# A change to a kernel

A Trainium2 kernel in Tile. Each change is traced through the code before it is run; then its result is given, and at the end why.

## The reference

~~~python
import jax, jax.numpy as jnp
from jax import lax
import numpy as np
D_MODEL = 1024
BATCH = 1
SEQ = 1024
DEPTH = 2
N_MIXERS = 2
N_ATTN_LAYERS = (DEPTH + 1) // 2
N_POOL_LAYERS = DEPTH // 2
GRID_W = 64
EPS = 1e-6
HEAD_DIM = 64
N_HEADS = D_MODEL // HEAD_DIM
N_KV_HEADS = 4
GQA_GROUP = N_HEADS // N_KV_HEADS
Q_BLOCK = 128
ROPE_THETA = 10000.0
ROPE_PAIRS = HEAD_DIM // 4
QKV_DIM = (N_HEADS + 2 * N_KV_HEADS) * HEAD_DIM
POOL_WINDOWS = (2, 4, 8, 16)
N_POOL_GROUPS = len(POOL_WINDOWS)
POOL_GROUP_W = D_MODEL // N_POOL_GROUPS
MEM_LEN = 256
X_HEADS = 4
X_HEAD_DIM = D_MODEL // X_HEADS
D_FF = 2816
CONV_W = 3
kernel_name = "hybrid_axial_gqa_pool_encoder"
def rmsnorm(x, gain):
    x32 = x.astype(jnp.float32)
    y = x32 * lax.rsqrt(jnp.mean(x32 * x32, axis=-1, keepdims=True) + EPS)
    return (y * gain.astype(jnp.float32)).astype(x.dtype)
def axial_rope_tables(seq_len):
    n_rows = seq_len // GRID_W
    row = jnp.repeat(jnp.arange(n_rows, dtype=jnp.float32), GRID_W)
    col = jnp.tile(jnp.arange(GRID_W, dtype=jnp.float32), n_rows)
    inv_freq = ROPE_THETA ** (-jnp.arange(ROPE_PAIRS, dtype=jnp.float32) / ROPE_PAIRS)
    ang = jnp.stack([row[:, None] * inv_freq, col[:, None] * inv_freq], axis=1)
    return jnp.cos(ang), jnp.sin(ang)
def apply_axial_rope(x, cos, sin):
    b, s, h, d = x.shape
    xs = x.astype(jnp.float32).reshape(b, s, h, 2, 2, ROPE_PAIRS)
    x1, x2 = xs[..., 0, :], xs[..., 1, :]
    c = cos[None, :, None]
    sn = sin[None, :, None]
    out = jnp.stack([x1 * c - x2 * sn, x2 * c + x1 * sn], axis=-2)
    return out.reshape(b, s, h, d).astype(x.dtype)
def axial_gqa_attention(h, w_qkv, q_gain, k_gain, w_o):
    b, s, _ = h.shape
    qkv = h @ w_qkv
    q_end = N_HEADS * HEAD_DIM
    k_end = q_end + N_KV_HEADS * HEAD_DIM
    q = qkv[..., :q_end].reshape(b, s, N_HEADS, HEAD_DIM)
    k = qkv[..., q_end:k_end].reshape(b, s, N_KV_HEADS, HEAD_DIM)
    v = qkv[..., k_end:].reshape(b, s, N_KV_HEADS, HEAD_DIM)
    q = rmsnorm(q, q_gain)
    k = rmsnorm(k, k_gain)
    cos, sin = axial_rope_tables(s)
    q = apply_axial_rope(q, cos, sin) * (HEAD_DIM ** -0.5)
    k = apply_axial_rope(k, cos, sin)
    n_blk = s // Q_BLOCK
    qb = q.reshape(b, n_blk, Q_BLOCK, N_KV_HEADS, GQA_GROUP, HEAD_DIM).transpose(1, 0, 3, 4, 2, 5)
    kt = k.transpose(0, 2, 1, 3)
    vt = v.transpose(0, 2, 1, 3)
    def attend_block(q_blk):
        scores = jnp.einsum('bkgqd,bksd->bkgqs', q_blk, kt).astype(jnp.float32)
        p = jax.nn.softmax(scores, axis=-1).astype(vt.dtype)
        return jnp.einsum('bkgqs,bksd->bkgqd', p, vt)
    o = lax.map(attend_block, qb)
    o = o.transpose(1, 0, 4, 2, 3, 5).reshape(b, s, N_HEADS * HEAD_DIM)
    return o @ w_o
def multiscale_pool_mixer(h, w_grp, scale):
    b, s, d = h.shape
    hg = h.astype(jnp.float32).reshape(b, s, N_POOL_GROUPS, POOL_GROUP_W)
    csum = jnp.concatenate(
        [jnp.zeros((b, 1, N_POOL_GROUPS, POOL_GROUP_W), jnp.float32), jnp.cumsum(hg, axis=1)], axis=1)
    t = jnp.arange(s)[:, None]
    win = jnp.array(POOL_WINDOWS, dtype=jnp.int32)[None, :]
    lo = jnp.clip(t - win // 2, 0, s)
    hi = jnp.clip(t + win - win // 2, 0, s)
    s_hi = jnp.take_along_axis(csum, hi[None, :, :, None], axis=1)
    s_lo = jnp.take_along_axis(csum, lo[None, :, :, None], axis=1)
    count = (hi - lo).astype(jnp.float32)[None, :, :, None]
    mixed = (s_hi - s_lo) / count - hg
    y = jnp.einsum('bsgc,gcd->bsgd', mixed, w_grp.astype(jnp.float32)).reshape(b, s, d)
    return (y * scale.astype(jnp.float32)).astype(h.dtype)
def memory_cross_attention(h, mem_n, w_q, w_kv, w_o):
    b, s, _ = h.shape
    m = mem_n.shape[1]
    q = (h @ w_q).reshape(b, s, X_HEADS, X_HEAD_DIM) * (X_HEAD_DIM ** -0.5)
    kv = mem_n @ w_kv
    k = kv[..., :D_MODEL].reshape(b, m, X_HEADS, X_HEAD_DIM)
    v = kv[..., D_MODEL:].reshape(b, m, X_HEADS, X_HEAD_DIM)
    scores = jnp.einsum('bshd,bmhd->bhsm', q, k).astype(jnp.float32)
    p = jax.nn.softmax(scores, axis=-1).astype(v.dtype)
    o = jnp.einsum('bhsm,bmhd->bshd', p, v).reshape(b, s, D_MODEL)
    return o @ w_o
def conv_gated_ffn(h, w_up, conv_w, conv_b, w_down):
    u = h @ w_up
    up = jnp.pad(u, ((0, 0), (1, 1), (0, 0)))
    u = up[:, :-2] * conv_w[0] + up[:, 1:-1] * conv_w[1] + up[:, 2:] * conv_w[2] + conv_b
    gate, val = u[..., :D_FF], u[..., D_FF:]
    return (jax.nn.silu(gate) * val) @ w_down
def setup_inputs(seed: int = 0) -> dict:
    key = jax.random.key(seed)
    ks = jax.random.split(key, 24)
    f32 = jnp.float32
    def nrm(k, shape, scale):
        return jax.random.normal(k, shape, f32) * scale
    def gain(k, shape):
        return 1.0 + 0.05 * jax.random.normal(k, shape, f32)
    na, nb = N_ATTN_LAYERS, N_POOL_LAYERS
    return {
        "x": nrm(ks[0], (BATCH, SEQ, D_MODEL), 1.0),
        "mem": nrm(ks[1], (BATCH, MEM_LEN, D_MODEL), 1.0),
        "attn_norm": gain(ks[2], (na, D_MODEL)),
        "attn_w_qkv": nrm(ks[3], (na, D_MODEL, QKV_DIM), D_MODEL ** -0.5),
        "attn_q_gain": gain(ks[4], (na, HEAD_DIM)),
        "attn_k_gain": gain(ks[5], (na, HEAD_DIM)),
        "attn_w_o": nrm(ks[6], (na, N_HEADS * HEAD_DIM, D_MODEL), (N_HEADS * HEAD_DIM) ** -0.5),
        "pool_norm": gain(ks[7], (nb, D_MODEL)),
        "pool_w": nrm(ks[8], (nb, N_POOL_GROUPS, POOL_GROUP_W, POOL_GROUP_W), POOL_GROUP_W ** -0.5),
        "pool_scale": gain(ks[9], (nb, D_MODEL)),
        "xattn_norm": gain(ks[10], (DEPTH, D_MODEL)),
        "mem_norm": gain(ks[11], (DEPTH, D_MODEL)),
        "xattn_w_q": nrm(ks[12], (DEPTH, D_MODEL, D_MODEL), D_MODEL ** -0.5),
        "xattn_w_kv": nrm(ks[13], (DEPTH, D_MODEL, 2 * D_MODEL), D_MODEL ** -0.5),
        "xattn_w_o": nrm(ks[14], (DEPTH, D_MODEL, D_MODEL), D_MODEL ** -0.5),
        "ffn_norm": gain(ks[15], (DEPTH, D_MODEL)),
        "ffn_w_up": nrm(ks[16], (DEPTH, D_MODEL, 2 * D_FF), D_MODEL ** -0.5),
        "ffn_conv_w": nrm(ks[17], (DEPTH, CONV_W, 2 * D_FF), CONV_W ** -0.5),
        "ffn_conv_b": nrm(ks[18], (DEPTH, 2 * D_FF), 0.02),
        "ffn_w_down": nrm(ks[19], (DEPTH, D_FF, D_MODEL), D_FF ** -0.5),
        "final_norm": gain(ks[20], (D_MODEL,)),
    }
def reference(x, mem, attn_norm, attn_w_qkv, attn_q_gain, attn_k_gain, attn_w_o,
              pool_norm, pool_w, pool_scale,
              xattn_norm, mem_norm, xattn_w_q, xattn_w_kv, xattn_w_o,
              ffn_norm, ffn_w_up, ffn_conv_w, ffn_conv_b, ffn_w_down,
              final_norm):
    ia = 0
    ib = 0
    for i in range(DEPTH):
        if i % N_MIXERS == 0:
            x = x + axial_gqa_attention(rmsnorm(x, attn_norm[ia]), attn_w_qkv[ia],
                                        attn_q_gain[ia], attn_k_gain[ia], attn_w_o[ia])
            ia += 1
        else:
            x = x + multiscale_pool_mixer(rmsnorm(x, pool_norm[ib]), pool_w[ib], pool_scale[ib])
            ib += 1
        x = x + memory_cross_attention(rmsnorm(x, xattn_norm[i]), rmsnorm(mem, mem_norm[i]),
                                       xattn_w_q[i], xattn_w_kv[i], xattn_w_o[i])
        x = x + conv_gated_ffn(rmsnorm(x, ffn_norm[i]), ffn_w_up[i], ffn_conv_w[i],
                               ffn_conv_b[i], ffn_w_down[i])
    return rmsnorm(x, final_norm)
_drawn_inputs = setup_inputs
def setup_inputs(seed=0):
    import zlib
    import numpy as np
    out = dict(_drawn_inputs(seed))
    spreads = {}
    factors = {'attn_norm': 8.0,
     'attn_q_gain': 8.0,
     'attn_k_gain': 8.0,
     'xattn_norm': 7.677,
     'mem_norm': 5.33,
     'ffn_conv_b': 9.59,
     'pool_norm': 3.791,
     'pool_scale': 3.934,
     'ffn_norm': 3.691}
    for name, (base, spread) in spreads.items():
        noise = np.random.default_rng([zlib.crc32(name.encode()), seed]).standard_normal(out[name].shape)
        drawn = base * np.exp(spread * noise) if base else spread * noise
        out[name] = __import__('jax').numpy.asarray(drawn.astype(out[name].dtype))
    for name, factor in factors.items():
        out[name] = (out[name] * factor).astype(out[name].dtype)
    return out
~~~

## The kernel

This version passes the check below. Parts that the changes do not touch are left out, as marked.

~~~python
from contextlib import ExitStack
from functools import partial
import numpy as np
import concourse.bass as bass
import concourse.tile as tile
from concourse import mybir
from concourse.masks import make_identity
F32 = mybir.dt.float32
F32R = mybir.dt.float32r
AF = mybir.ActivationFunctionType
OP = mybir.AluOpType
AX = mybir.AxisListType
P = 128
D = 1024
S = 1024
NT = S // P
NK = D // P
# ... lines 18 to 21 left out
NKV = 4
# ... lines 23 to 26 left out
XH = 4
XHD = D // XH
FF = 2816
NF = FF // P
PAD = 8
PIECE = P - 2 * PAD
NPIECE = -(-S // PIECE)
LAST = S - (NPIECE - 1) * PIECE
# ... lines 35 to 48 left out
def band_table():
    t = np.arange(S)
    parts = []
    for w in WINDOWS:
        lo, hi = np.clip(t - w // 2, 0, S), np.clip(t + w - w // 2, 0, S)
        inside = (t[:, None] >= lo[None, :]) & (t[:, None] < hi[None, :])
        b = inside / (hi - lo)[None, :].astype(np.float64) - np.eye(S)
        first, last = np.zeros((P, PIECE)), np.zeros((P, LAST))
# ... lines 57 to 59 left out
    return np.ascontiguousarray(np.concatenate(parts, axis=1).astype(np.float32))
def skewed(n, *stages):
    for step in range(n + max(lag for lag, _ in stages)):
        for lag, stage in stages:
            if 0 <= step - lag < n:
                stage(step - lag)
class Slots:
    def __init__(self, tiles):
        self.tiles = tiles
        self.freed = {(i, h): 0 for i in range(len(tiles)) for h in range(2)}
        self.clock = 0
    def whole(self):
        return [i for i in range(len(self.tiles)) if (i, 0) in self.freed and (i, 1) in self.freed]
    def get(self):
        i = min(self.whole(), key=lambda i: max(self.freed[i, 0], self.freed[i, 1]))
        del self.freed[i, 0], self.freed[i, 1]
        return i
    def put(self, *slots):
        self.put_half(*((i, h) for i in slots for h in range(2)))
    def get_half(self):
        h = min(self.freed, key=lambda h: (self.freed[h], (h[0], 1 - h[1]) in self.freed))
        del self.freed[h]
        return h
    def put_half(self, *hs):
        self.clock += 1
        for h in hs:
            self.freed[h] = self.clock
    def v(self, i, a):
# ... lines 88 to 99 stand in the diff
    def norm(self, t):
        x = self.X[t]
        self.nc.vector.scalar_tensor_tensor(x, x, self.r.pop(t), self.gain, op0=OP.mult, op1=OP.mult)
    def turn(self, t):
        self.ps[t] = [self.kn.psB() for _ in range(2)]
        for b in range(NK):
            self.nc.tensor.transpose(self.ps[t][b // 4][:, b % 4 * P:(b % 4 + 1) * P],
                                     self.X[t][:, b * P:(b + 1) * P], self.kn.ident)
    def parts(self, name, t):
        if name not in self.H:
            self.H[name] = [self.R.get(), self.R.get()]
        return (self.R.v(s, 4)[:, :, t // 2 * P:(t // 2 + 1) * P] for s in self.H[name])
    def keep(self, name, t, src):
        self.kn.hi_lo(*self.parts(name, t), src.rearrange("p (a b) -> p a b", a=4))
    def late(self, name, t):
        lo, hi = self.LO, self.HI
        src = {"T2": self.X[t][:, hi], "T3": self.X[t][:, lo], "T4": self.X[t - 1][:, hi]}[name]
        self.keep(name, t, src)
    def sub(self, e, out, p, q):
        e.tensor_tensor(out=out, in0=p, in1=q, op=OP.subtract)
    def take1(self, t):
        nc, ps, lo, hi = self.nc, self.ps[t], self.LO, self.HI
        x, y = self.X[t - t % 2], self.X[t]
        nc.scalar.copy(y[:, lo], ps[0])
        if t % 2:
            self.sub(nc.vector, x[:, lo], ps[0], x[:, lo])
            self.sub(nc.vector, y[:, hi], ps[1], x[:, lo])
            self.sub(nc.vector, y[:, lo], ps[1], y[:, lo])
    def take2(self, t):
        nc, ps, lo, hi = self.nc, self.ps.pop(t), self.LO, self.HI
        x, y = self.X[t - t % 2], self.X[t]
        if t % 2 == 0:
            nc.scalar.copy(y[:, hi], ps[1])
            self.keep("B11", t, ps[0])
            self.keep("B21", t, ps[1])
        else:
            self.keep("T1", t, x[:, lo])
            self.keep("B22", t, ps[1])
            if t < 4:
                self.fourth(nc.gpsimd, t)
# ... lines 140 to 224 stand in the diff
            u = turns.get(i)
            if u is not None:
                self.turn(u)
            extras.get(i, lambda: None)()
            add(n, t)
            if n:
                self.rows(t)
            if u is not None:
                self.take1(u)
            if n:
# ... lines 235 to 291 stand in the diff
        pool = lambda name, **k: ctx.enter_context(tc.tile_pool(name=name, bufs=1, **k))
        self.cst = pool("cst")
        self.rp = pool("rslots")
        self.fp = pool("fp")
        self.st = pool("st")
        self.R = Slots([self.rp.tile([P, 2048], F32R, name=f"R{i}") for i in range(N_SLOTS)])
        nc = self.nc
        self.ident = self.cst.tile([P, P], F32, name="ident")
        make_identity(nc, self.ident)
        self.mh = self.cst.tile([P, 8], F32, name="mh")
        nc.vector.memset(self.mh, -0.5)
    def psA(self):
        return self.ps.tile([P, 1024], F32, name="pA", bufs=self.banks[0])
    def psB(self):
        return self.ps.tile([P, 512], F32, name="pB", bufs=self.banks[1])
    def psum(self, name, *banks):
        self.banks = banks
        self.ps = self.tc.tile_pool(name=name, bufs=1, space=bass.MemoryType.PSUM, reuse_waits="tile")
        return self.ps
    def scr(self):
# ... lines 312 to 317 stand in the diff
            nc.scalar.activation(hi, src, AF.Copy)
            nc.vector.tensor_tensor(out=lo, in0=src, in1=hi.bitcast(F32), op=OP.subtract)
        else:
            nc.scalar.activation(hi, src, AF.Copy, scale=scale)
            nc.vector.scalar_tensor_tensor(lo, src, scale, hi.bitcast(F32), op0=OP.mult, op1=OP.subtract)
    def load_w(self, hi, lo, src, a):
        rv = self.scr().rearrange("p (a b) -> p a b", a=a)
        self.nc.sync.dma_start(out=rv, in_=src)
        self.hi_lo(hi, lo, rv)
    def load_piece(self, w, c0, slots):
        src = w[:, c0:c0 + 256].rearrange("(k p) n -> p k n", p=P)
        h, l = (self.R_(s).rearrange("p (a b) -> p a b", a=8) for s in slots)
        for g in range(2):
            self.load_w(h[:, 4 * g:4 * g + 4], l[:, 4 * g:4 * g + 4], src[:, 4 * g:4 * g + 4, :], 4)
    def stage_piece(self, w, c0, slots, gs=(0, 1)):
        src = w[:, c0:c0 + 256].rearrange("(k p) n -> p k n", p=P)
        h, l = (self.R_(s).rearrange("p (a b) -> p a b", a=8) for s in slots)
        parts = []
        for g in gs:
            raw = self.scr().rearrange("p (a b) -> p a b", a=4)
            self.nc.sync.dma_start(out=raw, in_=src[:, 4 * g:4 * g + 4, :])
            parts.append(lambda raw=raw, g=g: self.hi_lo(h[:, 4 * g:4 * g + 4], l[:, 4 * g:4 * g + 4], raw))
# ... lines 340 to 342 left out
    def load_rows(self, w, n):
        slots = [self.R.get() for _ in range(4)]
        src = w[:, n * 512:(n + 1) * 512].rearrange("(k p) n -> p k n", p=P)
# ... lines 346 to 379 left out
    def mm3(self, out, ah, al, bh, bl, start, stop, more=False):
        mm = partial(self.nc.tensor.matmul, skip_group_check=more)
        mm(out, ah, bh, start=start, stop=False)
        mm(out, ah, bl, start=False, stop=False)
        mm(out, al, bh, start=False, stop=stop)
    def put_T(self, slots, t):
        def put(g, p):
            h, l = (self.R.v(s, 4)[:, :, (t % 4) * P:(t % 4 + 1) * P] for s in slots[2 * g:2 * g + 2])
            self.hi_lo(h, l, p)
# ... lines 389 to 392 left out
    def project(self, w, lhs, X, norm, free, ahead):
        ws = None
        go = []
        for n in range(2):
            ws = self.load_rows(w, n)
            def gemm(t):
# ... lines 399 to 408 left out
            def turn(t):
                if t == NT - 1:
                    go[0]()
                norm[1](t)
            skewed(NT, (0, gemm), *([(1, turn)] if n else []))
            self.R.put(*ws)
    def norm_into(self, X, gain):
        hT, hs = [], {}
        def first(t):
            hs[t] = self.scr()
            self.normed(X[t], gain, hs[t])
        def second(t):
# ... lines 421 to 424 left out
    def attention(self):
        nc, R, a, tc = self.nc, self.R, self.a, self.tc
# ... lines 427 to 431 left out
        Q, prs, OT, sums = {}, {}, [], {}
# ... lines 433 to 456 left out
        with tc.tile_pool(name="qk", bufs=1, reuse_waits="tile") as qk, self.psum("psq", 1, 6) as self.ps:
# ... lines 458 to 538 left out
            def load(i):
                hs[i] = self.scr()
                nc.sync.dma_start(out=hs[i], in_=xin[i * P:(i + 1) * P, :])
# ... lines 542 to 571 left out
            def split(i):
                turned[i] = split_k(turned[i], kst[i % 2]) if i < NT else split_q(turned[i])
            def turn(i):
                if i < NT:
                    turn_k(turned.pop(i), i)
                    if i == NT - 1:
                        R.put_half(*kst)
                else:
                    half, g, t = items[i]
                    turn_q(turned.pop(i), t, Q[g, half])
# ... lines 582 to 625 left out
        self.ps = self.ctx.enter_context(self.psum("ps", 2, 4))
        with tc.tile_pool(name="at", bufs=1, reuse_waits="tile") as at:
            PT = [[at.tile([P, 2048], F32R, name=f"PT{i}{j}") for j in range(2)] for i in range(2)]
            def parts(u):
                return (x.rearrange("p (a b) -> p a b", a=8) for x in PT[u // 2 % 2])
# ... lines 631 to 663 left out
        nc, R = self.nc, self.R
# ... lines 665 to 670 left out
            def put(g, p, t=t):
                hi, lo = (R.v(s, 8)[:, 4 * g:4 * g + 4, t * P:(t + 1) * P] for s in mT)
                self.hi_lo(hi, lo, p)
# ... lines 674 to 676 left out
        nc, R = self.nc, self.R
# ... lines 678 to 705 left out
    def cross_q(self, qT, c, half, ws, hT, ms=(0, 1)):
        R = self.R
# ... lines 708 to 718 left out
    def cross(self, i, hT, qT, ws):
        nc, R = self.nc, self.R
# ... lines 721 to 737 left out
        def scores(t):
# ... lines 739 to 749 left out
            p3 = pr.rearrange("p (h m) -> p h m", h=XH)
# ... lines 751 to 759 left out
        def turn(t):
            if t < 2:
                PT[t] = [R.get() for _ in range(4)]
            self.transposed(prs.pop(t), self.put_T(PT[t % 2], t // 2))
        def values(half, ms):
# ... lines 765 to 768 left out
            for m in ms:
                p = self.psB()
                cols = slice(m * P, (m + 1) * P)
                for k in range(2):
                    bh, bl = self.blk(pt, (m // 2) * 2 + k, slice(0, 512))
# ... lines 774 to 795 left out
    def conv_table(self, i):
# ... lines 797 to 801 left out
        def turn():
            cp = self.psB()[:, :4 * 2 * NF].rearrange("p (j f) -> p j f", j=4)
            for j in range(4):
                nc.tensor.transpose(cp[:, j, :], c3[:, j, :], self.ident[:2 * NF, :2 * NF])
            self.cv = self.cst.tile([P, 4, 2 * NF], F32, name="conv")
            nc.vector.tensor_copy(self.cv, cp)
        return turn
    def ffn(self, i, w, lhs, X, free, late):
        nc, R, a = self.nc, self.R, self.a
        Xd = self.tc.dram_tile([S, D], F32, name=f"Xd{i}")
        U = Seven(self, a["ffn_w_up"][i], lambda f: (f * P, (NF + f) * P), X, Xd, self.bcast(a["ffn_norm"][i]))
        def gemm(n, t):
# ... lines 814 to 816 left out
        def add(n, t):
            x = X[t][:, n * 512:(n + 1) * 512]
            nc.vector.tensor_tensor(out=x, in0=ps.pop(t), in1=x, op=OP.add)
        def freed(n, t):
            if t == NT - 1:
                R.put(*ws[n])
            if n:
                free(t)
        ps = {}
        ws = [self.load_rows(w, n) for n in range(2)]
        return self.ffn_main(i, U, X, Xd, late, partial(U.begin, gemm, add, freed, self.conv_table(i)))
    def ffn_main(self, i, U, X, Xd, late, begin):
        nc, R = self.nc, self.R
        wd = self.a["ffn_w_down"][i]
        G = self.tc.dram_tile([FF, S], F32, name=f"G{i}")
        C = {}
        def taps(name, j):
            def centre(f):
                u, c = U.bank[f][name], self.scr()
                C[name, f] = c
                nc.scalar.activation(c, u, AF.Identity, scale=self.cv[:, 1, j + f:j + f + 1],
                                     bias=self.cv[:, 3, j + f:j + f + 1])
            def left(f):
                u, c = U.bank[f][name], C[name, f]
                nc.vector.scalar_tensor_tensor(c[:, 1:], u[:, :S - 1], self.cv[:, 0, j + f:j + f + 1], c[:, 1:],
                                               op0=OP.mult, op1=OP.add)
            def right(f):
                u, c = U.bank[f].pop(name), C[name, f]
# ... lines 845 to 914 stand in the diff
                for k, f in enumerate(fs):
                    gh, gl = (R.hv(h)[:, t * P:(t + 1) * P] for h in hl["g", f])
                    dh, dl = (R.hv(h)[:, n * 512:(n + 1) * 512] for h in hl["d", f])
                    self.mm3(p, gh, gl, dh, dl, k == 0, k == len(fs) - 1)
                x = X[t][:, n * 512:(n + 1) * 512]
                nc.vector.tensor_tensor(out=x, in0=p, in1=x, op=OP.add)
        def free_round(fs):
            for f in fs:
                for kind in "gd":
                    R.put_half(*hl.pop((kind, f)))
        for r, fs in enumerate(rounds[:-1]):
            nxt = [(kind, f) for f in rounds[r + 1] for kind in ("g", "d")]
            if r == len(rounds) - 2:
                late()
            for t in range(NT):
                if nxt:
                    operand(*nxt.pop(0))
                down(t, fs)
            free_round(fs)
        return lambda t: down(t, rounds[-1]), lambda: free_round(rounds[-1])
    def pool_weights(self):
        nc, R, a = self.nc, self.R, self.a
# ... lines 937 to 945 left out
        for g in range(2):
            raw = self.scr()
# ... lines 948 to 956 left out
    def pool_mixer(self, X, wp, band, before, done, ready):
        nc, R, a = self.nc, self.R, self.a
# ... lines 959 to 962 left out
        def fetch(j):
            y = Y[j] = self.scr()
            n0, n1 = j * PIECE - PAD, min(j * PIECE + PIECE + PAD, S)
            for t in range(max(n0, 0) // P, (n1 - 1) // P + 1):
                c0, c1 = max(n0, t * P, 0), min(n1, (t + 1) * P)
                nc.sync.dma_start(out=y[c0 - n0:c1 - n0], in_=X[t][c0 - t * P:c1 - t * P])
            if j == 0:
                nc.sync.dma_start(out=y[:PAD], in_=X[0][:PAD])
# ... lines 971 to 991 left out
        def out(t):
            p = self.psA()
            m = mT.pop(t)
            for g in range(4):
                for k in range(2):
                    b = 2 * g + k
                    ah, al = (R.hv(h)[:, b * P:(b + 1) * P] for h in m)
# ... lines 999 to 1001 left out
        ws, parts = [], {}
        def load(g):
            if not g:
                ws.extend((R.get(), R.get()))
            parts[g], = self.stage_piece(a["xattn_w_q"][1], 0, ws, (g,))
# ... lines 1007 to 1032 left out
    def run(self):
        nc, R, a = self.nc, self.R, self.a
        OT = self.attention()
        xp = self.ctx.enter_context(self.tc.tile_pool(name="xres", bufs=1, reuse_waits="tile"))
        X = [xp.tile([P, D], F32, name=f"X{t}") for t in range(NT)]
# ... lines 1038 to 1057 left out
            def late():
                if i == 0:
                    ready["pool"] = self.pool_weights()
# ... lines 1061 to 1094 left out
~~~

## The check

Each version is built for the chip and then run in the instruction-level simulator with its race detector on. The run must end, and the outputs must be finite and agree with the reference within bounds. A version can fail by a data race, a semaphore race, a deadlock, NaN or inf, wrong values, a read of memory that it has not written, or a refusal by the build. The simulator fills memory that was never written with NaN and refuses most reads of bytes that still belong to an earlier tile. Tile gives a tile its slot at its first write; tiles of one tag take their slots in the order in which the code first writes them, while other ready work may be reordered; a deadlock over slots is found when the kernel is built. The race detector takes semaphore waits and drains, with what follows from them, as order. Queue order serves between TensorE's matmuls and transposes, except in the row-tile case below; on another engine it does not order a compute instruction's write after an earlier compute instruction's read, whatever the distance. It also counts as data races, when nothing orders them, two engines on one PSUM bank and 32-partition quadrant, reads included; two matmuls from different row tiles of one tiling mode into one bank and quadrant; and two Pool instructions in which different Q7 cores both read or both write the same 16 partitions, the cores being counted from each operand's start partition. A wait on an engine's compute instruction covers its earlier compute instructions. Most reads of SBUF or PSUM bytes last written under another tensor's name are refused, padding included.

## Change 1, to the kernel above

~~~diff
--- before.py
+++ after.py
@@ -88,12 +88,96 @@
         return self.tiles[i].rearrange("p (a b) -> p a b", a=a)
     def hv(self, h):
         return self.tiles[h[0]][:, h[1] * 1024:(h[1] + 1) * 1024]
+class Plan:
+    KINDS = {"product": ("PE", 2.72, 2.92), "turn": ("PE", 0.87, 1.07), "add": ("DVE", 0.60, 0.72),
+             "add2": ("DVE", 1.14, 1.25), "tap": ("DVE", 1.20, 1.31), "copy": ("ACT", 0.51, 0.65),
+             "copy2": ("ACT", 0.96, 1.10), "centre": ("ACT", 1.15, 1.28), "silu": ("ACT", 0.96, 1.10),
+             "load": ("SP", 0.40, 4.20), "store": ("SP", 0.40, 4.20)}
+    AHEAD = 30.0
+    def __init__(self, free, room):
+        self.free = {"PE": 0.0, "DVE": 0.0, "ACT": 0.0, "SP": 0.0, **free}
+        self.room = {pool: [0.0] * n for pool, n in room.items()}
+        self.ops, self.last, self.since, self.users, self.clock = [], {}, {}, {}, 0.0
+        self.known, self.pools, self.ended = {}, {}, {}
+    def add(self, kind, emit, reads=(), writes=(), take=(), uses=(), gives=None, late=None):
+        engine, busy, lag = self.KINDS[kind]
+        op = {"engine": engine, "busy": busy, "lag": lag, "emit": emit, "take": take, "gives": gives, "end": None,
+              "begin": 0.0, "due": float("inf"), "after": [], "keys": [k for _, k in take if k] + list(uses)}
+        if engine == "PE":
+            op["due"] = self.clock
+            self.clock += busy
+        if late is not None:
+            op["due"] = self.clock + late
+        for k in reads:
+            op["begin"] = max(op["begin"], self.known.get(k, 0.0))
+            op["after"] += [self.last[k]] if k in self.last else []
+            self.since.setdefault(k, []).append(op)
+        for k in writes:
+            op["after"] += ([self.last[k]] if k in self.last else []) + [o for o in self.since.get(k, []) if o is not op]
+            self.last[k], self.since[k] = op, []
+        for k in op["keys"]:
+            self.users.setdefault(k, []).append(op)
+        self.ops.append(op)
+    def hold(self, pool, key, ended=lambda: None):
+        self.pools[key], self.ended[key] = pool, ended
+    def run(self):
+        pools = self.pools
+        for op in reversed(self.ops):
+            for o in op["after"]:
+                o["due"] = min(o["due"], op["due"] - o["lag"])
+        for op in self.ops:
+            pools.update((k, pool) for pool, k in op["take"])
+        left = {e: [op for op in self.ops if op["engine"] == e] for e in self.free}
+        uses = {k: len(ops) for k, ops in self.users.items()}
+        takers = [op for op in self.ops if op["take"]]
+        def begin(op):
+            if any(o["end"] is None for o in op["after"]):
+                return None
+            t = max([self.free[op["engine"]], op["begin"]] + [o["end"] for o in op["after"]])
+            need = {}
+            for pool, _ in op["take"]:
+                need[pool] = need.get(pool, 0) + 1
+            for pool, n in need.items():
+                first = sum(p == pool for o in takers if o["end"] is None and o["due"] < op["due"] for p, _ in o["take"])
+                if len(self.room[pool]) < n + first:
+                    return None
+                t = max(t, sorted(self.room[pool])[n - 1])
+            return t if op["engine"] == "PE" else max(t, op["due"] - self.AHEAD)
+        while any(left.values()):
+            best = None
+            for e, ops in left.items():
+                found = [(t, op) for op in (ops[:1] if e == "PE" else ops) if (t := begin(op)) is not None]
+                if not found:
+                    continue
+                t0 = min(t for t, _ in found)
+                t, op = min((f for f in found if f[0] <= t0 + 0.01), key=lambda f: f[1]["due"])
+                for u, other in sorted(found, key=lambda f: f[1]["due"]):
+                    if u < t + op["busy"] and other["due"] < min(t + op["busy"], op["due"]):
+                        t, op = u, other
+                        break
+                if best is None or t < best[0]:
+                    best = t, e, op
+            t, e, op = best
+            left[e].remove(op)
+            for pool, _ in op["take"]:
+                self.room[pool].remove(min(self.room[pool]))
+            op["emit"]()
+            takers = [o for o in takers if o is not op]
+            self.free[e], op["end"] = t + op["busy"], t + op["lag"]
+            for k in op["keys"]:
+                uses[k] -= 1
+                if not uses[k] and k in pools:
+                    self.ended.get(k, lambda: None)()
+                    self.room[pools[k]].append(max(o["end"] for o in self.users[k]))
+            if op["gives"]:
+                pool, n = op["gives"]
+                self.room[pool] += [op["end"]] * n
 class Seven:
     LO, HI = slice(0, 512), slice(512, 1024)
     def __init__(self, kn, w, columns, X, Xd, gain):
         self.kn, self.nc, self.R = kn, kn.nc, kn.R
         self.w, self.columns, self.X, self.Xd, self.gain = w, columns, X, Xd, gain
-        self.H, self.raws, self.ops, self.bank, self.spare, self.ps, self.r = {}, {}, {}, {}, [], {}, {}
+        self.H, self.raws, self.place, self.ops, self.bank, self.ps, self.r = {}, {}, {}, {}, {}, {}, {}
     def rows(self, t):
         self.nc.sync.dma_start(out=self.Xd[t * P:(t + 1) * P, :], in_=self.X[t])
         self.r[t] = self.kn.row_rstd(self.X[t])
@@ -140,85 +224,73 @@
     def fourth(self, e, t):
         x, y, hi = self.X[t - 1], self.X[t], self.HI
         self.sub(e, x[:, hi], x[:, hi], y[:, hi])
-    def load(self, f, js=(0, 1)):
-        tiles = self.raws.setdefault(f, [])
-        more = len(js) if js == (0,) else 4 - len(tiles)
-        tiles.extend(self.spare.pop(0) if self.spare else self.kn.scr() for _ in range(more))
-        for j in js:
-            c = self.columns(f)[j]
-            src = self.w[:, c:c + P].rearrange("(k p) n -> p k n", p=P)
-            self.nc.sync.dma_start(out=tiles[j].rearrange("p (k n) -> p k n", k=NK), in_=src)
-    def blocks(self, f):
-        names = (("A11", "A12"), ("A21", "A22"), ("S1", "S2"), ("S3", "S4"))
-        return {n: r[:, h * 512:(h + 1) * 512] for r, pair in zip(self.raws[f], names) for h, n in enumerate(pair)}
-    def sums(self, f, *which):
-        b = self.blocks(f)
-        how = {"S1": ("A21", "A22", OP.add), "S2": ("S1", "A11", OP.subtract), "S4": ("A12", "S2", OP.subtract),
-               "S3": ("A11", "A21", OP.subtract)}
-        for n in which:
-            p, q, op = how[n]
-            self.nc.vector.tensor_tensor(out=b[n], in0=b[p], in1=b[q], op=op)
+    def load(self, f, j):
+        c = self.columns(f)[j]
+        src = self.w[:, c:c + P].rearrange("(k p) n -> p k n", p=P)
+        self.nc.sync.dma_start(out=self.raws[f][j].rearrange("p (k n) -> p k n", k=NK), in_=src)
+    def first_load(self, f, n):
+        self.raws[f] = [self.kn.scr() for _ in range(n)]
+        self.place[f] = [f"raw{f}{j}" for j in range(4)]
+        for j in range(min(n, 2)):
+            self.load(f, j)
+    AT = {"A11": (0, 0), "A12": (0, 1), "A21": (1, 0), "A22": (1, 1), "S1": (2, 0), "S2": (2, 1), "S3": (3, 0), "S4": (3, 1)}
+    SUMS = {"S1": ("A21", "A22", OP.add), "S2": ("S1", "A11", OP.subtract), "S4": ("A12", "S2", OP.subtract),
+            "S3": ("A11", "A21", OP.subtract)}
+    def block(self, f, name):
+        j, h = self.AT[name]
+        return self.raws[f][j][:, h * 512:(h + 1) * 512]
+    def sum(self, f, name):
+        p, q, op = self.SUMS[name]
+        self.nc.vector.tensor_tensor(out=self.block(f, name), in0=self.block(f, p), in1=self.block(f, q), op=op)
     def halves(self, h):
         return self.R.hv(h)[:, :512], self.R.hv(h)[:, 512:]
+    def high(self, f, name):
+        h = self.ops[f, name] = self.R.get_half()
+        self.kn.high(self.halves(h)[0], self.block(f, name))
+    def low(self, f, name):
+        self.kn.low(*self.halves(self.ops[f, name]), self.block(f, name))
     def split(self, f, *names):
         for name in names:
-            h = self.ops[f, name] = self.R.get_half()
-            self.kn.hi_lo(*self.halves(h), self.blocks(f)[name])
-    def product(self, f, left, right, out, start):
+            self.high(f, name)
+            self.low(f, name)
+    PRODUCTS = {2: ("A12", "B21", "x", "g", 0), 1: ("A11", "B11", "z", "g", 0), 5: ("S1", "T1", "y", "v", 1),
+                6: ("S2", "T2", "z", "g", 1), 3: ("S4", "B22", "y", "g", 1), 7: ("S3", "T3", "z", "v", 1),
+                4: ("A22", "T4", "z", "v", 0)}
+    def product(self, f, n):
         R = self.R
-        ah, al = (x.rearrange("p (k n) -> p k n", k=4) for x in self.halves(self.ops[f, left]))
+        left, right, bank = self.PRODUCTS[n][:3]
+        u = self.bank.setdefault(f, {})
+        more = bank in u
+        if not more:
+            u[bank] = self.kn.psA()[:, :512] if bank == "x" else self.kn.psB()
+        h = self.ops.pop((f, left))
+        ah, al = (x.rearrange("p (k n) -> p k n", k=4) for x in self.halves(h))
         bh, bl = (R.v(s, 4) for s in self.H[right])
         for k in range(4):
-            self.kn.mm3(out, ah[:, k], al[:, k], bh[:, k], bl[:, k], start and k == 0, k == 3, not start)
-        R.put_half(self.ops.pop((f, left)))
+            self.kn.mm3(u[bank], ah[:, k], al[:, k], bh[:, k], bl[:, k], not more and k == 0, k == 3, more)
+        R.put_half(h)
+    def read(self, f, n, how):
+        _, _, bank, name, h = self.PRODUCTS[n]
+        u = self.bank[f]
+        if name not in u:
+            u[name] = self.kn.scr()
+        out, p = self.half(u[name], h), u[bank].rearrange("p (t c) -> p t c", c=P)
+        if how == "copy":
+            self.nc.scalar.copy(out, p)
+        else:
+            self.nc.vector.tensor_tensor(out=out, in0=p, in1=out, op=OP.add)
     @staticmethod
     def half(u, h):
         return u.rearrange("p (t h c) -> p h t c", h=2, c=P)[:, h]
-    def put(self, u, h, p):
-        self.nc.scalar.copy(self.half(u, h), p.rearrange("p (t c) -> p t c", c=P))
-    def add(self, u, h, p):
-        u = self.half(u, h)
-        self.nc.vector.tensor_tensor(out=u, in0=p.rearrange("p (t c) -> p t c", c=P), in1=u, op=OP.add)
-    def p2(self, f):
-        x = self.kn.psA()[:, :512]
-        self.product(f, "A12", "B21", x, True)
-        u = self.bank[f] = {"g": self.kn.scr()}
-        return lambda: self.put(u["g"], 0, x)
-    def p1(self, f):
-        u = self.bank[f]
-        z = u["z"] = self.kn.psB()
-        self.product(f, "A11", "B11", z, True)
-        return lambda: self.add(u["g"], 0, z)
-    def p5(self, f):
-        u = self.bank[f]
-        y = u["y"] = self.kn.psB()
-        self.product(f, "S1", "T1", y, True)
-        u["v"] = self.kn.scr()
-        return lambda: self.put(u["v"], 1, y)
-    def p6(self, f):
-        u = self.bank[f]
-        self.product(f, "S2", "T2", u["z"], False)
-        return lambda: self.put(u["g"], 1, u["z"])
-    def p3(self, f):
-        u = self.bank[f]
-        self.product(f, "S4", "B22", u["y"], False)
-        return lambda: self.add(u["g"], 1, u["y"])
-    def p7(self, f):
-        u = self.bank[f]
-        self.product(f, "S3", "T3", u["z"], False)
-        return lambda: self.add(u["v"], 1, u["z"])
-    def p4(self, f):
-        u = self.bank[f]
-        self.product(f, "A22", "T4", u["z"], False)
-        return lambda: self.put(u["v"], 0, u["z"])
-    def begin(self, gemm, add, free, between, gate):
+    def begin(self, gemm, add, free, between):
         late, split = self.late, self.split
         steps = ((0, 0), (0, 2), (1, 0), (1, 2), (0, 4), (1, 4), (0, 6), (1, 6),
                  (0, 1), (1, 1), (0, 3), (1, 3), (0, 5), (0, 7), (1, 5), (1, 7))
         turns = {3: 0, 4: 2, 6: 4, 8: 6, 10: 1, 12: 3, 15: 5}
-        extras = {1: between, 2: lambda: self.load(0), 6: lambda: self.load(1, (0,)), 7: lambda: self.sums(0, "S1", "S2", "S4", "S3"),
+        extras = {1: between, 2: lambda: self.first_load(0, 4), 6: lambda: self.first_load(1, 1),
+                  7: lambda: [self.sum(0, n) for n in self.SUMS],
                   14: lambda: (split(0, "A12", "A11"), late("T2", 1), late("T2", 3)),
-                  15: lambda: split(1, "A12", "A11")}
+                  15: lambda: late("T3", 1)}
         for i, (n, t) in enumerate(steps):
             gemm(n, t)
             free(n, t)
@@ -235,57 +307,67 @@
                 self.norm(t)
             if u is not None:
                 self.take2(u)
-        dve = self.nc.vector
-        read = {2: self.p2(0), 1: self.p1(0)}
-        self.turn(t)
-        read[2]()
-        self.take1(t)
-        self.take2(t)
-        split(0, "S1")
-        read[2], read[0], read[5] = self.p2(1), self.p1(1), self.p5(0)
-        read[2]()
-        late("T2", t)
-        split(0, "S2")
-        read[1]()
-        late("T2", 5)
-        read[6] = self.p6(0)
-        split(0, "S4")
-        read[0]()
-        late("T3", 1)
-        late("T3", 3)
-        read[5]()
-        read[3] = self.p3(0)
-        late("T3", 5)
-        late("T3", 7)
-        split(0, "S3")
-        self.fourth(dve, 5)
-        self.fourth(dve, 7)
-        self.spare.extend(self.X[j] for j in (1, 3, 5))
-        self.load(1, (1,))
-        late("T4", 1)
-        read[6]()
-        read[7] = self.p7(0)
-        for j in (3, 5, 7):
-            late("T4", j)
-        split(0, "A22")
-        self.spare.extend(self.X[j] for j in (7, 0, 2, 4, 6))
-        self.load(2)
-        read[7]()
-        read[3]()
-        read[4] = self.p4(0)
-        self.sums(1, "S1")
-        split(1, "S1")
-        read[5] = self.p5(1)
-        self.sums(1, "S2")
-        split(1, "S2")
-        read[4]()
-        del self.raws[0]
-        gate[0]()
-        self.sums(1, "S4", "S3")
-        split(1, "S4")
-        read[5]()
-    def done(self, f):
-        self.spare.extend(self.raws.pop(f)[1 if f == 1 else 0:])
+    def plan_rest(self, plan):
+        X = lambda t, h: (f"X{t}", h)
+        nc, lo, hi = self.nc, self.LO, self.HI
+        def keep(name, t, src, *keys, uses=()):
+            parts = lambda: self.parts(name, t)
+            shaped = lambda: src().rearrange("p (a b) -> p a b", a=4)
+            plan.add("copy", lambda: self.kn.high(list(parts())[0], shaped()), keys, [("H", name, t)], uses=uses)
+            plan.add("add", lambda: self.kn.low(*parts(), shaped()), [*keys, ("H", name, t)], [("H", name, t)], uses=uses)
+        def sub(out, p, q, reads, writes, uses=(), late=None):
+            plan.add("add", lambda: self.sub(nc.vector, out(), p(), q()), reads, writes, uses=uses, late=late)
+        t = NT - 1
+        x, y = self.X[t - 1], self.X[t]
+        ps = lambda g: lambda: self.ps[t][g]
+        at = lambda ap, h: lambda: ap[:, h]
+        banks = [("turned", g) for g in range(2)]
+        plan.known.update({X(t, 0): 5.4, X(t, 1): 5.4})
+        plan.add("turn", lambda: self.turn(t), [X(t, 0), X(t, 1)], banks, [("B", k) for k in banks])
+        plan.add("copy", lambda: nc.scalar.copy(y[:, lo], self.ps[t][0]), banks[:1], [X(t, 0)], uses=banks[:1])
+        sub(at(x, lo), ps(0), at(x, lo), [banks[0], X(t - 1, 0)], [X(t - 1, 0)], banks[:1])
+        keep("T1", t, at(x, lo), X(t - 1, 0))
+        keep("B22", t, ps(1), banks[1], uses=banks[1:])
+        sub(at(y, hi), ps(1), at(x, lo), [banks[1], X(t - 1, 0)], [X(t, 1)], banks[1:], 3.5)
+        sub(at(y, lo), ps(1), at(y, lo), [banks[1], X(t, 0)], [X(t, 0)], banks[1:], 4.0)
+        for t in (5, 7):
+            keep("T2", t, at(self.X[t], hi), X(t, 1))
+        for t in (3, 5, 7):
+            keep("T3", t, at(self.X[t], lo), X(t, 0))
+        for t in (5, 7):
+            x, y = self.X[t - 1], self.X[t]
+            sub(at(x, hi), at(x, hi), at(y, hi), [X(t - 1, 1), X(t, 1)], [X(t - 1, 1)])
+        for t in (1, 3, 5, 7):
+            keep("T4", t, at(self.X[t - 1], hi), X(t - 1, 1))
+    def plan_load(self, plan, f, *js):
+        for j in js:
+            plan.add("load", partial(self.load, f, j), (), [(self.place[f][j], h) for h in range(2)], uses=[self.place[f][j]])
+    def spot(self, f, name):
+        j, h = self.AT[name]
+        return self.place[f][j], h
+    def plan_left(self, plan, f, sums, names):
+        for n in sums:
+            spots = [self.spot(f, m) for m in (*self.SUMS[n][:2], n)]
+            plan.add("add", partial(self.sum, f, n), spots[:2], spots[2:], uses={s[0] for s in spots})
+        for n in names:
+            at, op = self.spot(f, n), ("op", f, n)
+            plan.add("copy", partial(self.high, f, n), [at], [op], [("half", op)], at[:1])
+            plan.add("add", partial(self.low, f, n), [at, op], [op], uses=[at[0], op])
+    def plan_product(self, plan, f, n, last):
+        left, right, bank, name, h = self.PRODUCTS[n]
+        op, fresh = ("op", f, left), n in (2, 1, 5)
+        def emit():
+            self.product(f, n)
+            if last:
+                self.R.put(*self.H.pop(right))
+        plan.add("product", emit, [op] + [("H", right, t) for t in (1, 3, 5, 7)], [(bank, f)],
+                 [("A" if bank == "x" else "B", (bank, f))] if fresh else (), [op] + ([] if fresh else [(bank, f)]),
+                 ("half", 4) if last else None)
+        u, new = (name, f), n in (2, 5)
+        how = "add" if (u, h) in plan.last else "copy"
+        plan.add(how, partial(self.read, f, n, how),
+                 [(bank, f)] + ([(u, h)] if how == "add" else []), [(u, h)], [("scr", u)] if new else (),
+                 [(bank, f)] + ([] if new else [u]))
 class Kernel:
     def __init__(self, ctx, tc, a, out):
         self.ctx, self.tc, self.nc, self.a, self.out = ctx, tc, tc.nc, a, out
@@ -312,6 +394,10 @@
         return self.fp.tile([P, 1024], F32, name="scr", bufs=6)
     def stat(self, n, name):
         return self.st.tile([P, n], F32, name=name, bufs=4)
+    def high(self, hi, src):
+        self.nc.scalar.activation(hi, src, AF.Copy)
+    def low(self, hi, lo, src):
+        self.nc.vector.tensor_tensor(out=lo, in0=src, in1=hi.bitcast(F32), op=OP.subtract)
     def hi_lo(self, hi, lo, src, scale=None):
         nc = self.nc
         if scale is None:
@@ -845,70 +931,98 @@
                 nc.vector.scalar_tensor_tensor(c[:, :S - 1], u[:, 1:], self.cv[:, 2, j + f:j + f + 1], c[:, :S - 1],
                                                op0=OP.mult, op1=OP.add)
             return centre, left, right
-        G0, G1, G2 = taps("g", 0)
-        V0, V1, V2 = taps("v", NF)
+        taps = {"g": taps("g", 0), "v": taps("v", NF)}
         def silu(f):
             nc.scalar.activation(C["g", f], C["g", f], AF.Silu)
         def gated(f):
-            c = C.pop(("v", f))
+            c = C["v", f]
             nc.vector.tensor_tensor(out=c, in0=c, in1=C.pop(("g", f)), op=OP.mult)
-            nc.sync.dma_start(out=G[f * P:(f + 1) * P, :], in_=c)
+        def store(f):
+            nc.sync.dma_start(out=G[f * P:(f + 1) * P, :], in_=C.pop(("v", f)))
+        def plan_conv(plan, name, f):
+            u, c = (name, f), ("conv", name, f)
+            ins = [(u, 0), (u, 1)]
+            centre, left, right = taps[name]
+            plan.add("centre", partial(centre, f), ins, [c], [("scr", c)], [u])
+            plan.add("tap", partial(left, f), [*ins, c], [c], uses=[u, c])
+            plan.add("tap", partial(right, f), [*ins, c], [c], uses=[u, c])
+        def plan_gated(plan, f, late):
+            g, v = ("conv", "g", f), ("conv", "v", f)
+            plan.add("add2", partial(gated, f), [g, v], [v], uses=[g, v])
+            plan.add("store", partial(store, f), [v], uses=[v], late=late)
         rounds = [list(range(f, min(f + 4, NF))) for f in range(0, NF, 4)]
-        hl = {}
+        hl, raw = {}, {}
+        def fetch(kind, f):
+            raw[kind, f] = self.scr()
+            nc.sync.dma_start(out=raw[kind, f], in_=(G if kind == "g" else wd)[f * P:(f + 1) * P, :])
+        def high(kind, f):
+            hs = hl[kind, f] = [R.get_half(), R.get_half()]
+            self.high(R.hv(hs[0]), raw[kind, f])
+        def low(kind, f):
+            self.low(*(R.hv(h) for h in hl[kind, f]), raw.pop((kind, f)))
         def operand(kind, f):
-            raw = self.scr()
-            nc.sync.dma_start(out=raw, in_=(G if kind == "g" else wd)[f * P:(f + 1) * P, :])
-            hs = hl[kind, f] = [R.get_half(), R.get_half()]
-            self.hi_lo(R.hv(hs[0]), R.hv(hs[1]), raw)
-        first = [(kind, f) for f in rounds[0] for kind in ("g", "d")]
-        A12, A11, S1, S2, S4, S3, A22 = "A12", "A11", "S1", "S2", "S4", "S3", "A22"
-        p2 = lambda f: U.p2(f + 1)
-        def sums(n, *names):
-            return lambda f: f + n < NF and U.sums(f + n, *names)
-        def split(*names):
-            return lambda f: f + 1 < NF and U.split(f + 1, *names)
-        def ahead(f):
-            if f == NF - 1:
-                operand(*first.pop(0))
-        def load(f):
-            if f + 2 < NF:
-                U.load(f + 2)
-        def done(f):
-            if f + 1 < NF:
-                U.done(f + 1)
-        def back(what):
-            return lambda f: what(f - 1)
-        steady = ((U.p1, load, back(V1), split(A12), ahead), (U.p5, back(V2), split(A11), ahead),
-                  (U.p6, back(gated), split(S1), ahead), (U.p3, G0, split(S2), sums(1, S4, S3), ahead),
-                  (U.p7, G1, split(S4), ahead), (p2, G2, split(S3), silu),
-                  (U.p4, V0, split(A22), done, sums(2, S1, S2), ahead))
-        second = ((U.p6, lambda f: U.split(f, S3, A22), lambda f: U.done(f), back(G1)),
-                  (U.p3, back(G2), back(silu), back(V0), lambda f: U.sums(f + 1, S1, S2), split(A12)),
-                  (U.p7, back(V1), G0, split(A11)), (p2, load, back(V2), lambda f: U.sums(f + 1, S4, S3), split(S1)),
-                  (U.p4, G1, split(S2), back(gated), G2, silu, V0, split(S4, S3, A22), done, sums(2, S1, S2)))
-        def pair(f, todo):
-            for product, *then in todo:
-                read = product(f) if product is not p2 or f + 1 < NF else lambda: None
-                read()
-                for what in then:
-                    what(f)
+            fetch(kind, f)
+            high(kind, f)
+            low(kind, f)
+        def plan_operand(plan, kind, f, late):
+            o, parts = ("raw", kind, f), [("part", kind, f, j) for j in range(2)]
+            plan.add("load", partial(fetch, kind, f), (), [o], [("scr", o)])
+            plan.add("copy2", partial(high, kind, f), [o], parts, [("half", None)] * 2, [o])
+            plan.add("add2", partial(low, kind, f), [o, *parts], parts, uses=[o], late=late)
+        def up():
+            begin()
+            names = ("A12", "A11", "S1", "S2", "S4", "S3", "A22")
+            U.H["T4"] = [R.get(), R.get()]
+            plan = Plan({"DVE": 6.5, "ACT": 4.9}, {"scr": 2, "A": 2, "B": 4, "half": len(R.freed)})
+            for f, js in ((0, (1, 2, 3)), (1, (0,))):
+                for j in js:
+                    plan.hold("scr", U.place[f][j])
+            for name in names[:2]:
+                plan.hold("half", ("op", 0, name))
+            places = {1: (1, 3, 5), 0: (7, 0, 2, 4), 2: (6, 1, 3, 5)}
+            U.raws[1].extend(X[t] for t in places[1])
+            U.place[1][1:] = [f"X{t}" for t in places[1]]
+            for f in range(2, NF):
+                U.raws[f], U.place[f] = ([what(t) for t in places[f % 2 * 2]] for what in (X.__getitem__, "X{}".format))
+            order = [(2, 0), (1, 0), None, (2, 1), (1, 1), (5, 0), (5, 1), (3, 0), (3, 1), (6, 0), (6, 1), (7, 0), (7, 1),
+                     (4, 0), (2, 2), (4, 1)]
+            for f in range(2, NF):
+                order += [(1, f), (5, f), (6, f), (3, f), (7, f)] + ([(2, f + 1)] if f + 1 < NF else []) + [(4, f)]
+            U.plan_load(plan, 1, 1)
+            U.plan_left(plan, 0, (), names[2:])
+            U.plan_left(plan, 1, U.SUMS, names)
+            done = set()
+            for item in order:
+                if item is None:
+                    U.plan_rest(plan)
+                    continue
+                n, f = item
+                if n == 2 and f > 1:
+                    U.plan_load(plan, f, 0, 1)
+                    U.plan_left(plan, f, U.SUMS, names)
+                U.plan_product(plan, f, n, f == NF - 1)
+                done.add(item)
+                if n in (3, 6) and {(3, f), (6, f)} <= done:
+                    plan_conv(plan, "g", f)
+                    c = ("conv", "g", f)
+                    plan.add("silu", partial(silu, f), [c], [c], uses=[c])
+                if n == 4:
+                    plan_conv(plan, "v", f)
+                    plan_gated(plan, f, {0: 6.0, 1: 10.0, 2: 14.0, NF - 1: 8.0}.get(f, 17.0))
+            late = 0.0
+            for f in rounds[0]:
+                for kind in "dg":
+                    plan_operand(plan, kind, f, late)
+                    late += 0.3
+            home = [X[t] for t in places[0] + places[2]]
+            for t, h in enumerate(places[0] + places[2]):
+                def back(t=t):
+                    X[t] = home[t]
+                    nc.sync.dma_start(out=X[t], in_=Xd[t * P:(t + 1) * P, :])
+                plan.add("load", back, (), [(f"X{h}", j) for j in range(2)], late=4.0 + 11.0 * t)
+            plan.run()
         with self.tc.manual_schedule():
-            begin((lambda: G0(0),))
-            pair(1, second)
-            for f in range(2, NF - 1):
-                pair(f, steady)
-        pair(NF - 1, steady)
-        V1(NF - 1)
-        V2(NF - 1)
-        gated(NF - 1)
-        for s in U.H.values():
-            R.put(*s)
-        free = list(U.spare)
-        for t in range(NT):
-            X[t] = free[t]
-            nc.sync.dma_start(out=X[t], in_=Xd[t * P:(t + 1) * P, :])
-        while first:
-            operand(*first.pop(0))
+            up()
         def down(t, fs):
             for n in range(2):
                 p = self.psB()
~~~

### Trace

1. Hunks in order.
 - `Plan`: a trace-time list scheduler with engine estimates, keys and pool counts.
 - `Seven` loads: `first_load`, `place`, `block`, `sum`, `high`, `low`. They touch `scr` (6 bufs), the X tiles and half slots of R.
 - `PRODUCTS`, `product`, `read`: psA/psB banks x, y, z and `scr` outputs.
 - `begin`: extras changed. Step 6 loads one tile of f=1, and step 15 runs `late("T3", 1)` where it ran `split(1, ...)`.
 - `plan_rest`, `plan_load`, `plan_left`, `plan_product` replace the hand-ordered tail and `done`.
 - `Kernel.high`, `Kernel.low`: the two halves of `hi_lo`.
 - `ffn_main`: `up` builds and runs the plan; the end reloads X from Xd.

2. Does `Plan` keep program meaning? A read appends `self.last[k]` to `after`; a write appends the last writer and all readers since. `begin(op)` returns None while any `o["end"] is None`. So for one key, the emission order of conflicting ops is the order of the `plan.add` calls. Tile then builds real dependencies from emission order. Meaning therefore rests on the order in which ops are added.

3. Do the late-bound names in `plan_rest` go wrong? `lambda: self.turn(t)` and `self.ps[t][g]` see the last `t`. The last loop is `for t in (1, 3, 5, 7)`, so t=7, which is NT-1. `y` in the copy lambda ends as X[7] from the loop `for t in (5, 7)`. `at(x, lo)` binds its argument. `keep` has its own `t`. These all agree with the intended tile.

4. Is the last turn the same arithmetic? The old `take1(7)` copies ps0 to X7 lo, then X6 lo = ps0 - X6 lo, X7 hi = ps1 - X6 lo, X7 lo = ps1 - X7 lo. The plan adds these four with matching keys, with T1 and B22 between the second and the third. Equal. Operands are legal: ScalarE and VectorE read PSUM, each subtraction has one PSUM input, and no Pool operand is in PSUM.

5. `scr` count. `first_load(0, 4)` takes 4 and `first_load(1, 1)` takes 1, together 5 of 6; the `ffn_norm` gain holds the sixth until `begin` ends. The f=0 tile 0 holds A11 and A12, split in `begin` at step 14, and all four sums ran at step 7. That leaves 4 live, matching `"scr": 2` and the four `hold` calls.

6. PSUM count. `psum("ps", 2, 4)` gives A 2 slots and B 4 slots. x takes A; y, z and the two turned banks take B. `plan_product` takes only for n in (2, 1, 5), and the banks return after their last user. Room matches.

7. Half slots. `"half": len(R.freed)` is read after T4's `R.get` pair. The other H pairs exist by then: B11, B21, T1, B22, T2 from earlier steps, T3 from step 15. The (1,7) gemm frees `ws[1]` before the step 15 extra. No shortage shows in the printed lines; N_SLOTS is left out.

8. Places for f=1. `places[1]` is (1, 3, 5), so `U.place[1]` becomes [raw10, X1, X3, X5] and `U.raws[1]` becomes [scr, X[1], X[3], X[5]]. With `AT`, A21/A22 sit in X1, S1 in X3 half 0, S2 in X3 half 1, S3 in X5 half 0 and S4 in X5 half 1.

9. Who still needs X1, X3, X5 after `begin`? `begin` did `late` for T2 t=1 and t=3, and T3 t=1. X1 is therefore free. `plan_rest` still adds `for t in (5, 7): keep("T2", ...)`, which reads ("X5", 1), and `for t in (3, 5, 7): keep("T3", t, at(self.X[t], lo), X(t, 0))`, which reads ("X3", 0) and ("X5", 0). The subtraction X4 hi - X5 hi reads ("X5", 1) too.

10. Which is added first, the f=1 sums or these reads? The lines in `up` are `U.plan_load(plan, 1, 1)`, `U.plan_left(plan, 0, (), names[2:])`, `U.plan_left(plan, 1, U.SUMS, names)`, and only then `for item in order`, whose third item is None and calls `U.plan_rest(plan)`. So all four sums of f=1 are added before `plan_rest`.
 - Sum S1 of f=1: writes=[("X3", 0)], so `last[("X3", 0)]` is that op.
 - `keep("T3", 3)`: reads ("X3", 0), so `after` holds the S1 op. It cannot be emitted until S1 has been.
 - T3 t=5 follows S3, T2 t=5 follows S4, and X4 hi - X5 hi follows S4.
 By step 2 this order is forced, whatever the estimates.

11. Could the physical tiles differ from the keys? `raws[1][2]` is `X[3]` itself and `at(self.X[3], lo)` is columns 0 to 511 of the same tile. `block(1, "S1")` is `raws[1][2][:, 0:512]`. Same bytes, so A21 + A22 of the weights stands where the transposed activation difference for t=3 stood.

12. Is a cycle made? Every `after` edge points to an earlier-added op. S1 waits only for loads of raw10 and X1. The first products need nothing from X3 or X5, and the overwritten reads simply run later. No hang follows. Tile tracks X3's accesses and orders them with semaphores, so no race: the bytes are written, under their own name, and finite.

13. What is spoiled? H["T3"] for t=3 and t=5 feeds product 7 for every f; H["T2"] t=5 feeds product 6; T4 t=5 takes the bad X4 hi and feeds product 4. These recombine into u for gate and value of several token blocks in all 22 feature tiles. Weight sums instead of activation differences is an error as large as the values themselves, in both layers' FFN.

14. The rest, briefly. For f=2, `places[0]` is (7, 0, 2, 4); its loads are added after `plan_rest`, so their WAR keys are right. f=3 uses (6, 1, 3, 5), also after. The reload `X[t] = home[t]` permutes all eight tiles, each written after the last users of both halves. `turn` for t=7 has long been emitted when `X[7]` is rebound, since the reloads of home tiles wait on later f. The G load in `fetch` has no plan key on its store; stores for f=0 to 3 are due early and the operands come at the end.

15. Weighing: the overwrite of X3 and X5 is certain on every schedule and gives finite, ordered, wrong numbers. Any slot or PSUM trouble is only possible and finds no support in steps 5 to 7. The forecast is a mismatch against the reference.

Verdict before the run: it gives wrong values (chance of passing: 4 in 100).

### Result

The version gave wrong values.

~~~text
output 0 (1, 1024, 1024): relative error 7.477e-01 (under 2e-2 is asked for); farthest at (0, 680, 888): 2.823448419570923 for -3.3502211570739746
~~~

## Trying a fix

Step 10 found this fault: the feature-1 sums are added before `U.plan_rest`. The relative error 7.477e-01 against 2e-2 and the 2.82 for -3.35 at (0, 680, 888) fit its finite wrong operands. `plan_left` for feature 1 must follow the rest, yet precede product (2, 1).

~~~diff
--- before.py
+++ after.py
@@ -991,9 +991,9 @@
             U.plan_load(plan, 1, 1)
             U.plan_left(plan, 0, (), names[2:])
-            U.plan_left(plan, 1, U.SUMS, names)
             done = set()
             for item in order:
                 if item is None:
                     U.plan_rest(plan)
+                    U.plan_left(plan, 1, U.SUMS, names)
                     continue
                 n, f = item
~~~

The sums into X3 and X5 now take the T2, T3 and subtraction reads as predecessors, and product (2, 1) still finds its operand key. The early load writes only X1, which the rest never reads. Those reads take no pool slot, so no cycle forms, though raw10 is held longer and the emission order shifts. A slot deadlock or a second fault under the large error is the remaining risk. Chance of passing: 85 in 100.

The patched version passed the check.

The run confirms that adding the sums after `U.plan_rest(plan)` is enough in the simulator; the patched version was not run on a chip. The patch cures the fault. The sums of feature 1 now wait for the reads of X3 and X5 that the data need, so the only overlap given up is one that was wrong. The load of X1 keeps its early place, and the new `Plan` stays whole.

## Why change 1 failed

In `Plan.add` a read waits for `self.last[k]`, the last writer added so far, so add order is data order; the rule comes from the kernel's own code. Before the change, `self.spare.extend(self.X[j] for j in (1, 3, 5))` stood after the T2 and T3 copies and `self.fourth(dve, 7)`, which kept weights out of live tiles. A chip would be harmed too: the code asks for these values in this order.

The trace in hindsight. The forecast was right. Steps 10 and 11 decided it, by setting `U.plan_left(plan, 1, U.SUMS, names)` against the later `U.plan_rest(plan)`. Step 12 is false in "S1 waits only for loads of raw10 and X1": S1 is A21 + A22, both in X1, and raw10 was loaded in `begin`, outside the plan. The finding is not affected. Step 7 rested on the left-out N_SLOTS. Step 13's "both layers' FFN" rests on left-out lines of `run`. Step 14's doubt about the unkeyed G load stands in the patched version too, whose pass shows that it did no damage in that schedule.

To carry over. When a hand order becomes a dependency list keyed by add order, and buffers are reused in it, check for each reused tile that every read of the old contents is added before the first op that writes the new contents.
